# A change to a kernel

A Trainium2 kernel in raw Bass. Each change is traced through the code before it is run; then its result is given, and at the end why.

## The inputs

From the reference program:

~~~python
D_MODEL = 1024
BATCH = 1
SEQ = 256
DEPTH = 2
N_EVEN = (DEPTH + 1) // 2
N_ODD = DEPTH // 2
EPS = 1e-6
GRID_W = 64
MEM_LEN = 256
MEM_HEADS = 4
MEM_HEAD_DIM = 64
MEM_WIDTH = MEM_HEADS * MEM_HEAD_DIM
NA_HEADS = 12
NA_HEAD_DIM = 64
NA_WIDTH = NA_HEADS * NA_HEAD_DIM
NA_WIN_ROWS = 8
NA_WIN_COLS = 16
NA_QBLOCK = 16
NA_BAND = 32
GLA_HEADS = 4
GLA_DK = 96
GLA_DV = 192
GLA_KW = GLA_HEADS * GLA_DK
GLA_VW = GLA_HEADS * GLA_DV
GLA_GATE_RANK = 16
GLA_GATE_NORM = 16.0
GLA_CHUNK = 64
D_FF = 2816
N_EXPERTS = 8
TOP_K = 2
D_FF_EXPERT = 3584
MOE_BLOCK = 256
MIX_WIDTH = NA_WIDTH + MEM_WIDTH
EVEN_IN = 3 * NA_WIDTH + MEM_WIDTH
ODD_IN = 2 * GLA_KW + 2 * GLA_VW + 2 * GLA_GATE_RANK + MEM_WIDTH
kernel_name = "hybrid_natten_gla_moe_encoder"
_drawn_inputs = setup_inputs
def setup_inputs(seed: int = 0) -> dict:
    key = jax.random.key(seed)
    ks = iter(jax.random.split(key, 32))
    D = D_MODEL
    def nrm(shape, scale):
        return scale * jax.random.normal(next(ks), shape, jnp.float32)
    def gain(shape):
        return 1.0 + nrm(shape, 0.02)
    return {
        "x": nrm((BATCH, SEQ, D), 1.0),
        "mem": nrm((BATCH, MEM_LEN, D), 1.0),
        "even_norm1": gain((N_EVEN, D)),
        "even_w_in": nrm((N_EVEN, D, EVEN_IN), D ** -0.5),
        "even_rpb": nrm((N_EVEN, NA_HEADS, 2 * NA_WIN_ROWS - 1, 2 * NA_WIN_COLS - 1), 0.2),
        "even_w_out": nrm((N_EVEN, MIX_WIDTH, D), MIX_WIDTH ** -0.5),
        "even_norm2": gain((N_EVEN, D)),
        "even_w_gate": nrm((N_EVEN, D, D_FF), D ** -0.5),
        "even_w_up": nrm((N_EVEN, D, D_FF), D ** -0.5),
        "even_w_down": nrm((N_EVEN, D_FF, D), D_FF ** -0.5),
        "odd_norm1": gain((N_ODD, D)),
        "odd_w_in": nrm((N_ODD, D, ODD_IN), D ** -0.5),
        "odd_w_gk_fwd": nrm((N_ODD, GLA_GATE_RANK, GLA_KW), GLA_GATE_RANK ** -0.5),
        "odd_b_gk_fwd": nrm((N_ODD, GLA_KW), 0.1),
        "odd_w_gk_bwd": nrm((N_ODD, GLA_GATE_RANK, GLA_KW), GLA_GATE_RANK ** -0.5),
        "odd_b_gk_bwd": nrm((N_ODD, GLA_KW), 0.1),
        "odd_g_norm": gain((N_ODD, GLA_DV)),
        "odd_w_out": nrm((N_ODD, MIX_WIDTH, D), MIX_WIDTH ** -0.5),
        "odd_norm2": gain((N_ODD, D)),
        "odd_w_router": nrm((N_ODD, D, N_EXPERTS), D ** -0.5),
        "odd_w_gate": nrm((N_ODD, N_EXPERTS, D, D_FF_EXPERT), D ** -0.5),
        "odd_w_up": nrm((N_ODD, N_EXPERTS, D, D_FF_EXPERT), D ** -0.5),
        "odd_w_down": nrm((N_ODD, N_EXPERTS, D_FF_EXPERT, D), D_FF_EXPERT ** -0.5),
        "mem_norm": gain((D,)),
        "w_mem_kv": nrm((D, 2 * MEM_WIDTH), D ** -0.5),
        "final_norm": gain((D,)),
    }
def setup_inputs(seed=0):
    import zlib
    import numpy as np
    out = dict(_drawn_inputs(seed))
    spreads = {}
    factors = {'even_norm1': 2.964,
     'odd_b_gk_fwd': 17.678,
     'mem_norm': 8.0,
     'final_norm': 21.973,
     'even_norm2': 5.982,
     'odd_w_gk_fwd': 7.024,
     'odd_w_gk_bwd': 8.0,
     'odd_b_gk_bwd': 8.0,
     'odd_g_norm': 59.508,
     'odd_norm2': 8.0,
     'odd_norm1': 2.762}
    for name, (base, spread) in spreads.items():
        noise = np.random.default_rng([zlib.crc32(name.encode()), seed]).standard_normal(out[name].shape)
        drawn = base * np.exp(spread * noise) if base else spread * noise
        out[name] = __import__('jax').numpy.asarray(drawn.astype(out[name].dtype))
    for name, factor in factors.items():
        out[name] = (out[name] * factor).astype(out[name].dtype)
    return out
~~~

## The kernel

This version passes the check below. Parts that the changes do not touch are left out, as marked.

~~~python
from contextlib import ExitStack
import concourse.bass as bass
from concourse import mybir
ALU = mybir.AluOpType
ACT = mybir.ActivationFunctionType
F32 = mybir.dt.float32
F32R = mybir.dt.float32r
I32 = mybir.dt.int32
U32 = mybir.dt.uint32
AX_X = mybir.AxisListType.X
P = 128
D = 1024
T = 256
TT = T // P
KD = D // P
# ... lines 16 to 34 left out
CUT = 3
# ... lines 36 to 62 left out
BY_TOKEN = [(t, n) for t in range(TT) for n in range(2)]
BY_HALF = [(t, n) for n in range(2) for t in range(TT)]
BIAS_A, BIAS_B, BIAS_GROUPS = 4, 6, -(-GRID_W // 7)
def moe_pieces(j):
# ... lines 67 to 74 left out
    (a, i, _), (b, k, _) = found
# ... lines 76 to 124 left out
def build(nc, col, tables, shifts, x, mem, gains, rpb, gate_aug, g_norm, router, mem_kv, even_in, even_out,
          even_gate, even_up, even_down, odd_in, odd_out, exp_gate, exp_up, exp_down, out):
    with ExitStack() as ctx:
        def sb(name, shape, dt=F32):
            return ctx.enter_context(nc.sbuf_tensor(name, shape, dt))
        def sem(name):
            return ctx.enter_context(nc.semaphore(name))
        ps = ctx.enter_context(nc.psum_tensor("ps", [P, 8, 512], F32))
# ... lines 133 to 137 left out
        xt_both = sb("xt_both", [P, KD, 2 * T], F32R)
        xt_hi, xt_lo = xt_both[:, :, 0:T], xt_both[:, :, T:2 * T]
# ... lines 140 to 148 left out
        gain_of = sb("gain_of", [P, 5 * KD])
# ... lines 150 to 162 left out
        rt_gained = sb("rt_gained", [P, KD, E])
# ... lines 164 to 169 left out
        rt_sb = states[:].rearrange("p d k n -> p (d k n)")[:, 0:KD * E].rearrange("p (k e) -> p k e", k=KD)
        with nc.sbuf_tensor("memT", [P, 2, KD, T], F32R) as memT:
# ... lines 172 to 186 left out
        take(2 * KD * T - top[0])
        mem_at = top[0]
        bias = take(NA_HEADS * NDR * GRID_W).rearrange("p (x c) -> p x c", c=GRID_W)
        gain_rows = arena[0:5 * KD, mem_at:mem_at + P]
# ... lines 191 to 227 left out
        pick = take(TT * P).rearrange("p (t s) -> p t s", t=TT)
# ... lines 229 to 234 left out
        gx_hi, gx_lo = xt_hi[:, :, 0:P], xt_lo[:, :, 0:P]
        y_rows = arena[:, r_at + D:r_at + 2 * D]
        row_pick = xt_both[:, 0:TT, P:2 * P]
        y_hi, y_lo = xt_both[:, 2:4, :], xt_both[:, 4:6, :]
        def moe_raw(j):
            flat = {"raw": raw[:].rearrange("p r n -> p (r n)"),
                    "arena": arena[:, ARENA - ARENA_PLACES * HALF:ARENA],
                    "states": states[:].rearrange("p d k n -> p (d k n)")}
            at, pieces = 0, []
            for where, i, halves in moe_pieces(j):
                pieces.append((at, flat[where][:, HALF * i:HALF * (i + halves)]))
                at += HALF * halves
            return pieces
        def cum_ps(d):
            return ps[0:DK, 6 - 2 * d:8 - 2 * d, :].rearrange("p b (n c) -> p (b n) c", c=CH)
        def mixed(pair, p):
            return pair[0][:, p, :] if p < 4 else pair[1][:, (p - 4) // 2, T * (p % 2):T * (p % 2 + 1)]
        def turn_ps(i, b):
# ... lines 253 to 258 stand in the diff
            return ps[:, bank, :].rearrange("p (k t) -> p k t", k=2)[:, :, tokens]
        def out_ps(first_bank, c, t):
            return ps[:, 4 + (first_bank + 2 * c + t) % 4, :]
        top[0] = r_at
        def by_expert():
            return take(TT * E).rearrange("p (t e) -> p t e", t=TT)
        h_turned = arena[:, 0:KD * T].rearrange("p (k t) -> p k t", k=KD)
        r_logit, r_cand, r_rest, r_mask, r_past, r_place = (by_expert() for _ in range(6))
        r_one = take(2 * TT * E).rearrange("p (j t e) -> p j t e", j=2, t=TT)
        r_one1, r_one2 = r_one[:, 0], r_one[:, 1]
        r_prods = take(2 * TT * E).rearrange("p (j t e) -> p j t e", j=2, t=TT)
        r_slot = take(2 * TT).rearrange("p (j t) -> p j t", j=2)
        r_m1, r_m2, r_idx, r_gap, r_gap_exp, r_w1 = (take(TT) for _ in range(6))
        r_over, r_number, r_shift = take(E), take(E), take(E)
# ... lines 273 to 279 left out
        landed = [sem(f"landed_{r}") for r in range(RAW)]
        moe_land = [sem(f"moe_land_{q}") for q in range(MOE_SEMS)]
        hi_ready, lo_ready, slot_done = sem("hi_ready"), sem("lo_ready"), sem("slot_done")
        tables_in, rpb_in, mem_in, x_in, gain_in, gains_in, early_in = (
            sem("tables_in"), sem("rpb_in"), sem("mem_in"), sem("x_in"), sem("gain_in"), sem("gains_in"), sem("early_in"))
        gnorm_in, router_in, gate_w_in, stored = (
            sem("gnorm_in"), sem("router_in"), sem("gate_w_in"), sem("stored"))
        half_ready, zT_ones, at_zeroed = sem("half_ready"), sem("zT_ones"), sem("at_zeroed")
        sumsq_ready, eps_added, rstd_ready, gains_turned, gains_ready = (
            sem("sumsq_ready"), sem("eps_added"), sem("rstd_ready"), sem("gains_turned"), sem("gains_ready"))
        xn_ready = [sem(f"xn_ready_{t}") for t in range(TT)]
        turned, xt_hi_ready, xt_lo_ready = sem("turned"), sem("xt_hi_ready"), sem("xt_lo_ready")
        kv_copied_a, kv_copied_v = sem("kv_copied_a"), sem("kv_copied_v")
        rp_zeroed, rp_parts, bias_mm, bias_ready = sem("rp_zeroed"), sem("rp_parts"), sem("bias_mm"), sem("bias_ready")
        in0_copied_a, in0_copied_v = sem("in0_copied_a"), sem("in0_copied_v")
        scores_done, scores_max, probs_exp, probs_ready, probs_turned, probsT_ready, heads_done = (
            sem("scores_done"), sem("scores_max"), sem("probs_exp"), sem("probs_ready"),
            sem("probs_turned"), sem("probsT_ready"), sem("heads_done"))
        root_spread, root_kept, ff_scaled = sem("root_spread"), sem("root_kept"), sem("ff_scaled")
        mix_hi, mix_lo, out_bank, out_added = sem("mix_hi"), sem("mix_lo"), sem("out_bank"), sem("out_added")
        ff_rest, ff_sum, ff_silu, ff_hid, ff_hi, ff_lo, ff_bank, ff_added = (
            sem("ff_rest"), sem("ff_sum"), sem("ff_silu"), sem("ff_hid"), sem("ff_hi"), sem("ff_lo"), sem("ff_bank"), sem("ff_added"))
        in1_copied_a, in1_copied_v = sem("in1_copied_a"), sem("in1_copied_v")
        root1_spread, root1_kept, rstd2_ready, qm1_ready = (
            sem("root1_spread"), sem("root1_kept"), sem("rstd2_ready"), sem("qm1_ready"))
        gk_zeroed, zT_ready, gate_done, gate_abs, gate_exp, gate_ln, gate_ready = (
            sem("gk_zeroed"), sem("zT_ready"), sem("gate_done"), sem("gate_abs"), sem("gate_exp"),
            sem("gate_ln"), sem("gate_ready"))
        cum_done, blast_ready, decay_ready, exps_done, diff_ready, qk_ready = (
            sem("cum_done"), sem("blast_ready"), sem("decay_ready"),
# ... lines 310 to 315 stand in the diff
        sgn_ready, o_turned = sem("sgn_ready"), sem("o_turned")
        rt_ready, h_turns, h_copied_a, h_copied_v = (
            sem("rt_ready"), sem("h_turns"), sem("h_copied_a"), sem("h_copied_v"))
        dve_own = sem("dve_own")
        logits_done, gap_ready, gap_exp, masks_ready, ranks_done, units_ready = (
            sem("logits_done"), sem("gap_ready"), sem("gap_exp"), sem("masks_ready"),
            sem("ranks_done"), sem("units_ready"))
        silu_ready, hid_ready, hid_turned, hT_hi_ready, hT_lo_ready = (
            sem("silu_ready"), sem("hid_ready"), sem("hid_turned"), sem("hT_hi_ready"), sem("hT_lo_ready"))
        pick_ready, gathered, gx_hi_ready, gx_lo_ready = (
            sem("pick_ready"), sem("gathered"), sem("gx_hi_ready"), sem("gx_lo_ready"))
        slots_cleared, row_ids_in, slots_ready, slots_kept, slots_in = (
            sem("slots_cleared"), sem("row_ids_in"), sem("slots_ready"), sem("slots_kept"), sem("slots_in"))
        y_half, y_ready, slot_known, h_kept, pool_turn2 = (
            sem("y_half"), sem("y_ready"), sem("slot_known"), sem("h_kept"), sem("pool_turn2"))
        pool_turn, rows_kept, rows_known, rows_in = (
            sem("pool_turn"), sem("rows_kept"), sem("rows_known"), sem("rows_in"))
        y_hi_ready, y_lo_ready, y_spread, h_summed = (
            sem("y_hi_ready"), sem("y_lo_ready"), sem("y_spread"), sem("h_summed"))
        h_back = [sem(f"h_back_{t}") for t in range(TT)]
# ... lines 336 to 338 left out
        def _(sp):
            def put(n, src):
                if n >= RAW:
                    sp.wait_ge(lo_ready, n - RAW + 1)
                k, width = src.shape[1], src.shape[2]
                sp.dma_start(raw[:, n % RAW, 0:k * width].rearrange("p (k n) -> p k n", k=k),
                             src).then_inc(landed[n % RAW], 16)
# ... lines 346 to 392 left out
            def expert_loads(base, e, count=UNIT_SLOTS, first_unit=False):
                wg, wu, wd = (w[bass.ds(e, 1)].rearrange("e (k p) f -> p (e k) f", p=P)
                              for w in (exp_gate, exp_up, exp_down))
                src = {}
                for c in range(NC):
                    for half in range(2):
                        cols = slice(FC * c, FC * (c + 1))
                        src[moe_slot("gate", c, half)] = wg[:, 4 * half:4 * half + 4, cols]
                        src[moe_slot("up", c, half)] = wu[:, 4 * half:4 * half + 4, cols]
                        src[moe_slot("down", c, half)] = wd[:, 4 * c + 2 * half:4 * c + 2 * half + 2, :]
                for j in range(count):
# ... lines 404 to 410 left out
                    pieces = moe_raw(j)
                    k = src[j].shape[1] // len(pieces)
                    for i, (_, dst) in enumerate(pieces):
                        sp.dma_start(dst.rearrange("p (k n) -> p k n", k=k),
                                     src[j][:, k * i:k * (i + 1), :]).then_inc(moe_land[j % MOE_SEMS], 16)
# ... lines 416 to 437 left out
        def _(act):
            cut = [0]
            def high_to(last):
                while cut[0] <= last:
# ... lines 442 to 449 left out
                    act.activation(w_hi[:, n % CUT, 0:w], raw[:, n % RAW, 0:w], ACT.Copy).then_inc(hi_ready, 1)
# ... lines 451 to 454 left out
            def mean_squares(i, src, pieces):
                for t, n in pieces:
                    cols = slice(512 * n, 512 * (n + 1))
                    act.activation(xn[:, t, cols], src[:, t, cols], ACT.Square, scale=float(D) ** -0.5,
                                   accum_out=ss[:, TT * i + t, n:n + 1]).then_inc(sumsq_ready, 1)
            def turned_high(i):
                for b in range(4):
                    act.wait_ge(turned, 4 * i + b + 1)
                    for k in (2 * b, 2 * b + 1):
                        ins = act.activation((memT_hi if i == 0 else xt_hi)[:, k, :],
                                             turn_ps(i, b)[:, T * (k % 2):T * (k % 2 + 1)], ACT.Copy,
                                             scale=gain_of[:, KD * i + k:KD * i + k + 1])
                    ins.then_inc(xt_hi_ready, 1)
            def norm(i, src, tokens):
                for t in tokens:
                    k = TT * i + t
                    act.wait_ge(rstd_ready, k + 1)
                    for n in range(2):
                        cols = slice(512 * n, 512 * (n + 1))
                        act.activation(xn[:, t, cols], src[:, t, cols], ACT.Copy,
                                       scale=rstd[:, k:k + 1]).then_inc(xn_ready[t], 1)
            def exps(m):
                for a in range(2):
# ... lines 478 to 481 left out
                    for t in range(TT):
                        src = ps[:, 2 + a, T * t:T * (t + 1)] if PAIRS0[m] >= 6 else s_a[:, a, t, :]
                        act.activation(s_a[:, a, t, :], src, ACT.Exp, bias=stat[:, n, t, 0:1],
                                       accum_out=stat[:, n, t, 1:2]).then_inc(probs_exp, 1)
            def probs_high(m, a):
# ... lines 487 to 490 left out
                act.activation(pT_a[:, a].rearrange("p j q -> p (j q)"), ps[:, 4, :], ACT.Copy).then_inc(probsT_ready, 1)
            def mixed_high(m):
                act.wait_ge(heads_done, 2 * m + 2)
                act.activation(mixed((xt_hi, hT_hi), PAIRS0[m]), ps[:, 5, 0:T], ACT.Copy).then_inc(mix_hi, 1)
            act.wait_ge(mem_in, 16)
            mean_squares(0, mem_sb, BY_TOKEN)
# ... lines 497 to 500 left out
            mean_squares(1, h, BY_TOKEN)
# ... lines 502 to 506 left out
            for b in range(2):
                act.activation(mkT[:, b, :], ps[:, 4 + b, 0:T], ACT.Copy).then_inc(kv_copied_a, 1)
            def in0_copy(b):
                act.wait_ge(slot_done, S_IN0 + 2 * b + 2)
                c = IN0_BLOCKS[b]
                src = ps[:, 0, :]
                if c < 3:
                    dst, src = qkT[:, 4 * c:4 * c + 2, :], src.rearrange("p (i t) -> p i t", i=2)
                elif c == 3:
                    dst = v0[:, 0, 0:512]
                else:
                    dst, src = v0[:, :, 512:768], src.rearrange("p (t n) -> p t n", t=TT)
                act.activation(dst, src, ACT.Copy, scale=float(HEAD) ** -0.5 if c < 2 else 1.0).then_inc(in0_copied_a, 1)
# ... lines 520 to 551 left out
            def second_part(dst, bank):
                act.activation(dst.rearrange("p (j t) -> p j t", j=2), ps[:, bank:bank + 2, T:2 * T],
                               ACT.Copy).then_inc(ff_rest, 1)
            for c in range(FF_N):
# ... lines 556 to 561 left out
                if c == 0:
                    act.wait_ge(root_spread, 1)
                    act.activation(root_row, ps[:, 4, 0:T], ACT.Copy).then_inc(root_kept, 1)
# ... lines 565 to 573 left out
                act.activation(hT_hi[:, c % 2, :], hid[:, c % 2, :], ACT.Copy).then_inc(ff_hi, 1)
                high_to(ff_slot("up", c) + CUT)
            high_to(S_IN1 - 2 + CUT)
            for q, piece in enumerate(BY_TOKEN):
# ... lines 578 to 586 left out
            act.activation(root1_row, ps[:, 6, 0:T], ACT.Copy).then_inc(root1_kept, 1)
            products(I_Q + 1)
            act.activation(qg[0:DK, 0:2, :], pair_of(qg, 0), ACT.Copy, scale=float(DK) ** -0.5).then_inc(in1_copied_a, 1)
# ... lines 590 to 592 left out
            for i in range(4):
                g = glog[:, i // 2, i % 2, :]
                act.wait_ge(gate_abs, i + 1)
                act.activation(g, g, ACT.Exp, scale=-1.0).then_inc(gate_exp, 1)
# ... lines 597 to 601 left out
            act.activation(kg[0:DK, 0:2, :], pair_of(kg, 2), ACT.Copy).then_inc(in1_copied_a, 1)
# ... lines 603 to 605 left out
            for d in range(2):
                for dst, sign in ((qe, 1.0), (ke, -1.0)):
                    act.activation(dst[0:DK, d].rearrange("p (n c) -> p n c", c=CH), cum_ps(d), ACT.Exp,
                                   scale=sign).then_inc(exps_done, 1)
                act.activation(decay[0:DK, d], blast[0:DK, d], ACT.Exp).then_inc(decay_ready, 1)
            def gates_silu(c):
                products(I_G + 2 * c + 1)
                for t in range(TT):
                    ins = act.activation(sg[:, t, 384 * c:384 * (c + 1)], ps[:, 2 * c + t, 0:384], ACT.Silu,
                                         scale=rstd[:, 3 * TT + t:3 * TT + t + 1])
                ins.then_inc(in1_copied_a, 1)
            gates_silu(0)
            for d in range(2):
                act.wait_ge(kd_turned, 2 * d + 2)
                act.activation(kdt[:, d], ps[:, 4 + 2 * d:6 + 2 * d, 0:KW], ACT.Copy).then_inc(kdt_ready, 1)
# ... lines 621 to 629 left out
            def mem1_probs(p):
                for i in (16 + 2 * p, 17 + 2 * p):
# ... lines 632 to 634 left out
                    act.activation(pT_b[:, i % 2].rearrange("p j q -> p (j q)"), ps[:, 6 + i % 2, :],
                                   ACT.Copy).then_inc(probsT_ready, 1)
            def mem1_high(p):
                act.wait_ge(heads_done, 18 + 2 * p)
                act.activation(hT_hi[:, 0, T * p:T * (p + 1)], ps[:, 3, 0:T], ACT.Copy).then_inc(mix_hi, 1)
# ... lines 640 to 647 left out
            act.activation(v1[:, 0, 0:384], ps[:, 0, 0:384], ACT.Copy, scale=rstd2[:, 0:1]).then_inc(in1_copied_a, 1)
# ... lines 649 to 653 left out
            act.activation(v1[:, 0, 384:768], ps[:, 2, 0:384], ACT.Copy, scale=rstd2[:, 0:1]).then_inc(in1_copied_a, 1)
            mem1_high(1)
            high_to(I_V + 3 + CUT)
            def heads_high(b):
                act.wait_ge(o_turned, b + 1)
                act.activation(xt_hi[:, 2 * b:2 * b + 2, :],
                               ps[:, b, :].rearrange("p (k t) -> p k t", k=2), ACT.Copy).then_inc(mix_hi, 1)
            for i in range(GH):
# ... lines 662 to 664 left out
                for t in range(TT):
# ... lines 666 to 668 left out
                    act.activation(junk[:, k % 2, :], o_ps(i, t), ACT.Square, scale=rstd[:, 3 * TT + t:3 * TT + t + 1],
# ... lines 670 to 672 left out
            def h_copy(turns, dst, src):
                act.wait_ge(h_turns, turns)
                act.activation(dst, src, ACT.Copy).then_inc(h_copied_a, 1)
# ... lines 676 to 680 left out
            high_to(S_OUT1 + 2 + CUT)
            act.wait_ge(out_added, 4 + 3)
            mean_squares(4, h, [(0, 1)])
            for t in range(TT):
                cols = slice(P * t, P * (t + 1))
                h_copy(2 + t, h_turned[:, 4:6, cols], turned_ps(2, cols))
            act.wait_ge(out_added, 4 + 4)
            mean_squares(4, h, [(1, 1)])
            high_to(S_MOE - 1 + CUT)
            act.wait_ge(gap_ready, 1)
            act.activation(r_gap_exp, r_gap, ACT.Exp).then_inc(gap_exp, 1)
            def gather_high(v, b):
                act.wait_ge(gathered, v * 2 + (b + 1))
# ... lines 694 to 705 stand in the diff
                    j, n = done[0], S_MOE + done[0]
                    so_far, per_unit = moe_landed(j)
                    act.wait_ge(moe_land[j % MOE_SEMS],
                                u * per_unit + (so_far + (per_unit if j >= UNIT_SLOTS else 0)))
                    act.wait_ge(slot_done, u * UNIT_SLOTS + (n - CUT + 1))
                    for at, src in moe_raw(j):
                        ins = act.activation(w_hi[:, n % CUT, at:at + src.shape[1]], src, ACT.Copy)
                    ins.then_inc(hi_ready, 1)
                    done[0] += 1
            def first_block(u, done, j0):
                high_unit(u, done, j0 + moe_slot("gate", 0, 1) + CUT)
                act.wait_ge(slot_done, u * UNIT_SLOTS + (S_MOE + j0 + moe_slot("gate", 0, 1) + 1))
                act.activation(silu_sb[:, 0, :], ps[:, 0, :], ACT.Silu).then_inc(silu_ready, 1)
            def rest_of_unit(u, last):
                done = [moe_slot("gate", 0, 1) + CUT + 1]
                end = UNIT_SLOTS - 1 if last else UNIT_SLOTS - 1 + CUT
                def hT_high(i):
# ... lines 723 to 725 left out
                    act.activation(hT_hi[:, i % 2, :], ps[:, 4, :], ACT.Copy).then_inc(hT_hi_ready, 1)
# ... lines 727 to 742 left out
                for n in range(2):
# ... lines 744 to 748 left out
                    if last:
                        act.activation(y_hi[:, n, :], ps[:, 5 + n, :], ACT.Copy,
                                       scale=slot_wt[:, 0:1]).then_inc(y_hi_ready, 1)
                    else:
                        act.activation(y_rows[:, 512 * n:512 * (n + 1)], ps[:, 5 + n, :], ACT.Copy,
                                       scale=slot_wt[:, 0:1]).then_inc(y_ready, 1)
# ... lines 755 to 767 left out
            for n in range(2):
                cols = slice(512 * n, 512 * (n + 1))
                act.activation(xn[:, 0, cols], xn[:, 0, cols], ACT.Copy,
                               scale=rstd[:, 5 * TT:5 * TT + 1]).then_inc(xn_ready[0], 1)
        @block.gpsimd
        def _(pool):
# ... lines 774 to 794 left out
            for i in range(GH):
                pool.wait_ge(o_squared, TT * (i + 1))
                k = slice(TT * i, TT * (i + 1))
                pool.tensor_scalar(gss[:, 1, k], gss[:, 0, k], 1.0 / DV, EPS, ALU.mult, ALU.add).then_inc(o_ms, 1)
# ... lines 799 to 834 left out
        def _(dve):
# ... lines 836 to 842 left out
            def low_to(last):
                while cut[0] <= last:
# ... lines 845 to 847 left out
                    dve.tensor_tensor(w_lo[:, n % CUT, 0:w], raw[:, n % RAW, 0:w],
                                      w_hi[:, n % CUT, 0:w].bitcast(F32), ALU.subtract).then_inc(lo_ready, 1)
                    cut[0] += 1
            def products(n):
                low_to(n + CUT)
                dve.wait_ge(slot_done, n + 1)
            def add_eps(i, pieces, tokens=range(TT)):
                for t in tokens:
                    k = TT * i + t
                    dve.wait_ge(sumsq_ready, 4 * i + pieces.index((t, 1)) + 1)
                    dve.tensor_scalar(ss[:, k, 0:1], ss[:, k, 0:1], ss[:, k, 1:2], EPS, ALU.add,
                                      ALU.add).then_inc(eps_added, 1)
            def norm(i, src, tokens):
                for t in tokens:
                    k = TT * i + t
                    dve.wait_ge(rstd_ready, k + 1)
                    for n in range(2):
# ... lines 865 to 873 stand in the diff
                    dve.scalar_tensor_tensor(xn[:, t, cols], src[:, t, cols], rstd[:, k:k + 1], gain[:, cols],
                                             ALU.mult, ALU.mult).then_inc(xn_ready[t], 1)
            def turned_low(i):
                for b in range(4):
                    dve.wait_ge(xt_hi_ready, 4 * i + b + 1)
                    hi, lo = (memT_hi, memT_lo) if i == 0 else (xt_hi, xt_lo)
                    for k in (2 * b, 2 * b + 1):
                        ins = dve.scalar_tensor_tensor(lo[:, k, :], turn_ps(i, b)[:, T * (k % 2):T * (k % 2 + 1)],
                                                       gain_of[:, KD * i + k:KD * i + k + 1], hi[:, k, :].bitcast(F32),
                                                       ALU.mult, ALU.subtract)
                    ins.then_inc(xt_lo_ready, 1)
            def scores_shifted(m):
                for a in range(2):
# ... lines 887 to 900 left out
            def probs_scaled(m):
                for a in range(2):
# ... lines 903 to 906 left out
                    for t in range(TT):
                        dve.tensor_scalar(s_a[:, a, t, :], s_a[:, a, t, :], stat[:, n, t, 2:3], None,
                                          ALU.mult).then_inc(probs_ready, 1)
            def mixed_low(m):
                dve.wait_ge(mix_hi, m + 1)
                p = PAIRS0[m]
                dve.tensor_tensor(mixed((xt_lo, hT_lo), p), ps[:, 5, 0:T], mixed((xt_hi, hT_hi), p).bitcast(F32),
                                  ALU.subtract).then_inc(mix_lo, 1)
# ... lines 915 to 921 left out
            def h_copy(turns, dst, src):
                dve.wait_ge(h_turns, turns)
                dve.tensor_copy(dst, src).then_inc(h_copied_v, 1)
# ... lines 925 to 934 left out
            dve.tensor_copy(gain_of[:], ps[:, 7, 0:5 * KD]).then_inc(gains_ready, 1)
            add_eps(0, BY_TOKEN)
# ... lines 937 to 940 left out
            add_eps(1, BY_TOKEN)
# ... lines 942 to 950 left out
            for q in (64, 96):
                r0 = DR0 - q // 32 % 2
                dve.wait_ge(rp_parts, q // 32 + 1)
                dve.tensor_tensor(rp_cut[q:q + 32], rp_a[q:q + 32, :, r0:r0 + NDR], rp_cut[q:q + 32].bitcast(F32),
                                  ALU.subtract).then_inc(rp_parts, 1)
# ... lines 956 to 958 left out
            def in0_copy(b):
                dve.wait_ge(slot_done, S_IN0 + 2 * b + 2)
                c = IN0_BLOCKS[b]
                src = ps[:, 1, :].rearrange("p (i t) -> p i t", i=2)
                if c in (0, 4):
                    i0 = 2 if c == 0 else 12
                    dve.tensor_scalar(qkT[:, i0:i0 + 2, :], src, float(HEAD) ** -0.5, None, ALU.mult
# ... lines 966 to 968 left out
                else:
                    dve.tensor_copy(qkT[:, 4 * c + 2:4 * c + 4, :], src).then_inc(in0_copied_v, 1)
# ... lines 971 to 994 left out
            dve.tensor_tensor(rt_gained[:], rt_sb[:], gain_of[:, 4 * KD:5 * KD].unsqueeze(2).broadcast_to([P, KD, E]),
                              ALU.mult).then_inc(rt_ready, 1)
# ... lines 997 to 1020 left out
            for c in range(FF_N):
# ... lines 1022 to 1029 left out
                dve.tensor_tensor(gate, gate, root_row.unsqueeze(1).broadcast_to([P, 2, T]),
                                  ALU.mult).then_inc(ff_scaled, 1)
# ... lines 1032 to 1036 left out
                dve.tensor_tensor(hid[:, c % 2, :], silu_sb[:, c % 2, :], hid[:, c % 2, :],
                                  ALU.mult).then_inc(ff_hid, 1)
                dve.wait_ge(ff_hi, c + 1)
                dve.tensor_tensor(hT_lo[:, c % 2, :], hid[:, c % 2, :], hT_hi[:, c % 2, :].bitcast(F32),
                                  ALU.subtract).then_inc(ff_lo, 1)
            low_to(S_IN1 - 2 + CUT)
            for q, (t, n) in enumerate(BY_TOKEN):
# ... lines 1044 to 1049 left out
                dve.scalar_tensor_tensor(hs, ps[:, 4 + 2 * t + n, :], rstd[:, k:k + 1], hs, ALU.mult, ALU.add
                                         ).then_inc(ff_added, 1)
            turned_low(3)
            add_eps(3, BY_TOKEN)
# ... lines 1054 to 1056 left out
            dve.tensor_tensor(zT[0:2 * RANK], ps[0:2 * RANK, 4, 0:T], root1_row[0:2 * RANK], ALU.mult).then_inc(zT_ready, 1)
            dve.scalar_tensor_tensor(qm1, ps[:, 5, :].rearrange("p (i t) -> p i t", i=2), float(HEAD) ** -0.5,
                                     root1_row.unsqueeze(1).broadcast_to([P, 2, T]), ALU.mult, ALU.mult
                                     ).then_inc(qm1_ready, 1)
            dve.wait_ge(rstd_ready, 4 * TT)
            dve.tensor_tensor(rstd2[:], rstd[:, 3 * TT:4 * TT], rstd[:, 3 * TT:4 * TT], ALU.mult).then_inc(rstd2_ready, 1)
            products(I_Q + 1)
            dve.tensor_scalar(qg[0:DK, 2:4, :], ps[0:DK, 1, :].rearrange("p (h t) -> p h t", h=2), float(DK) ** -0.5,
                              None, ALU.mult).then_inc(in1_copied_v, 1)
            for i in range(4):
                g = glog[:, i // 2, i % 2, :]
                dve.wait_ge(gate_ln, i + 1)
                dve.scalar_tensor_tensor(g, ps[:, 4 + i, 0:KW], 0.0, g, ALU.min, ALU.subtract
# ... lines 1070 to 1072 left out
            for d in range(2):
# ... lines 1074 to 1076 left out
                dve.tensor_tensor(bt[0:DK, d].rearrange("p (n c) -> p n c", c=CH),
                                  blast[0:DK, d].unsqueeze(2).broadcast_to([DK, GH * NCH, CH]), cum_ps(d),
                                  ALU.subtract).then_inc(diff_ready, 1)
            dve.wait_ge(in1_copied_a, 2)
            for d in range(2):
                dve.wait_ge(kd_exp, d + 1)
                dve.tensor_tensor(bt[0:DK, d], bt[0:DK, d], kg[0:DK].rearrange("p h t -> p (h t)"),
                                  ALU.mult).then_inc(kd_ready, 1)
            for d in range(2):
                for x, (dst, src) in enumerate(((qe, qg), (ke, kg))):
                    dve.wait_ge(exps_done, 2 * d + x + 1)
                    dve.tensor_tensor(dst[0:DK, d], dst[0:DK, d], src[0:DK].rearrange("p h t -> p (h t)"),
                                      ALU.mult).then_inc(qk_ready, 1)
# ... lines 1090 to 1094 left out
            def mem1_norm(p):
                for i in (16 + 2 * p, 17 + 2 * p):
# ... lines 1097 to 1099 left out
                    for t in range(TT):
                        dve.tensor_scalar(s_b[:, i % 3, t, :], s_b[:, i % 3, t, :], stat[:, i, t, 2:3], None,
                                          ALU.mult).then_inc(probs_ready, 1)
            def mem1_low(p):
                dve.wait_ge(mix_hi, 9 + p)
                dve.tensor_tensor(hT_lo[:, 0, T * p:T * (p + 1)], ps[:, 3, 0:T],
                                  hT_hi[:, 0, T * p:T * (p + 1)].bitcast(F32), ALU.subtract).then_inc(mix_lo, 1)
# ... lines 1107 to 1113 left out
            for t in range(TT):
                sg4 = sg[:, t, :].rearrange("p (h n) -> p h n", n=DV)
                ins = dve.scalar_tensor_tensor(sg4, sg4, rstd[:, 3 * TT + t:3 * TT + t + 1],
                                               gnb.unsqueeze(1).broadcast_to([P, GH, DV]), ALU.mult, ALU.mult)
# ... lines 1118 to 1123 left out
            dve.tensor_scalar(v1[:, 1, 0:384], ps[:, 1, 0:384], rstd2[:, 1:2], None, ALU.mult).then_inc(in1_copied_v, 1)
# ... lines 1125 to 1128 left out
            dve.tensor_scalar(v1[:, 1, 384:768], ps[:, 0, 0:384], rstd2[:, 1:2], None, ALU.mult).then_inc(in1_copied_v, 1)
            mem1_low(1)
            def o_norm(i):
                c = slice(DV * i, DV * (i + 1))
                dve.wait_ge(o_rstd, i + 1)
                for t in range(TT):
                    dve.scalar_tensor_tensor(o1[:, t, c], o_ps(i, t), gss[:, 2, TT * i + t:TT * i + t + 1],
                                             sg[:, t, c], ALU.mult, ALU.mult).then_inc(o_ready, 1)
# ... lines 1137 to 1140 left out
            for i in range(GH):
# ... lines 1142 to 1147 left out
                for k in (1, 2):
                    settle()
                    for d in range(2):
                        n = k if d == 0 else 3 - k
                        f = decay[0:DK, d, NCH * i + n:NCH * i + n + 1]
                        ins = dve.scalar_tensor_tensor(st[0:DK, d, k, :], st[0:DK, d, k - 1, :], f,
                                                       STATE_PS(d, k), ALU.mult, ALU.add)
# ... lines 1155 to 1173 left out
            for b in range(3):
# ... lines 1175 to 1177 left out
                dve.tensor_tensor(xt_lo[:, 2 * b:2 * b + 2, :], ps[:, b, :].rearrange("p (k t) -> p k t", k=2),
                                  xt_hi[:, 2 * b:2 * b + 2, :].bitcast(F32), ALU.subtract).then_inc(mix_lo, 1)
# ... lines 1180 to 1196 left out
            def first_of_largest(src, m, cand, idx, onehot):
                mark(dve.tensor_reduce(m, src, AX_X, ALU.max))
                settle()
                mark(dve.tensor_tensor(cand, src, over_e(m), ALU.is_equal))
                settle()
                mark(dve.scalar_tensor_tensor(cand, cand, -100.0, over_t(i8), ALU.mult, ALU.add))
# ... lines 1203 to 1211 left out
            mark(dve.scalar_tensor_tensor(r_rest, r_one1, NEG, r_logit, ALU.mult, ALU.add))
# ... lines 1213 to 1215 left out
            mark(dve.tensor_tensor(r_gap, r_m2, r_m1, ALU.subtract))
            settle()
            dve.wait_ge(rstd_ready, 5 * TT)
            dve.tensor_tensor(r_gap, r_gap, rstd[:, 4 * TT:5 * TT], ALU.mult).then_inc(gap_ready, 1)
# ... lines 1220 to 1225 left out
            dve.tensor_tensor(slot_pair[:, 1, :, 1], r_gap_exp, slot_pair[:, 0, :, 1], ALU.mult).then_inc(slots_ready, 1)
            dve.wait_ge(ranks_done, 1)
            dve.wait_ge(masks_ready, 1)
            mark(dve.scalar_tensor_tensor(r_cand, ps[:, 1, 0:TT * E].rearrange("p (t e) -> p t e", t=TT), 1.0,
                                          r_mask, ALU.add, ALU.mult))
# ... lines 1231 to 1233 left out
            for t in range(TT):
                k = 4 * TT + t
                dve.tensor_scalar(pick[:, t, :], iota, u_slot[:, t, 0:1], rstd[:, k:k + 1], ALU.is_equal, ALU.mult
                                  ).then_inc(pick_ready, 1)
            def gather_low(v, b):
                dve.wait_ge(gx_hi_ready, v * 2 + (b + 1))
                dve.tensor_tensor(gx_lo[:, 4 * b:4 * b + 4, :],
                                  ps[:, 2 + b, :].rearrange("p (k t) -> p k t", k=4),
                                  gx_hi[:, 4 * b:4 * b + 4, :].bitcast(F32), ALU.subtract
                                  ).then_inc(gx_lo_ready, 1)
            dve.wait_ge(ranks_done, 2)
            mark(dve.tensor_scalar(r_over, ps[:, 0, 0:E], float(P), None, ALU.is_gt))
            settle()
            mark(dve.tensor_tensor_scan(r_number, const("ones")[:, 0:E], r_over, 0.0, ALU.mult, ALU.add))
            settle()
            for j in range(3):
                mark(dve.scalar_tensor_tensor(r_sel[:, j, :], r_number, float(j + 1), r_over,
                                              ALU.is_equal, ALU.mult))
            settle()
            mark(dve.tensor_tensor(r_prod, r_sel, i8.unsqueeze(1).broadcast_to([P, 3, E]), ALU.mult))
            mark(dve.tensor_copy(unit_f[:, 0:1], r_number[:, E - 1:E]))
            settle()
# ... lines 1256 to 1269 stand in the diff
                    dve.wait_ge(hi_ready, u * UNIT_SLOTS + (n + 1))
                    for at, src in moe_raw(done[0]):
                        cols = slice(at, at + src.shape[1])
                        ins = dve.tensor_tensor(w_lo[:, n % CUT, cols], src,
                                                w_hi[:, n % CUT, cols].bitcast(F32), ALU.subtract)
                    ins.then_inc(lo_ready, 1)
                    done[0] += 1
            def hidden_product(u, j0, c):
                dve.wait_ge(slot_done, u * UNIT_SLOTS + (S_MOE + j0 + moe_slot("up", c, 1) + 1))
# ... lines 1279 to 1287 stand in the diff
            settle()
            mark(dve.tensor_scalar(r_shift, r_shift, float(E - 2), float(P), ALU.add, ALU.mult))
            settle()
            mark(dve.tensor_tensor(r_past, r_past, over_t(r_shift), ALU.mult))
            settle()
            mark(dve.tensor_tensor(r_place, r_place, r_past, ALU.add))
            settle()
            mark(dve.tensor_tensor(r_prods, r_one, r_place.unsqueeze(1).broadcast_to([P, 2, TT, E]), ALU.mult))
            settle()
            mark(dve.tensor_reduce(r_slot, r_prods, AX_X, ALU.add))
            settle()
            dve.tensor_copy(slot_of[:], r_slot).then_inc(slots_ready, 1)
            dve.memset(ss[:, TT * 5:TT * 6, :], 0.0).then_inc(y_ready, 1)
            up_end = moe_slot("up", 0, 1) + CUT
            low_unit(0, begun, up_end)
# ... lines 1303 to 1305 left out
            def rest_of_unit(u, last):
                done = [up_end + 1]
                end = UNIT_SLOTS - 1 if last else UNIT_SLOTS - 1 + CUT
                def hT_low(i):
                    dve.wait_ge(hT_hi_ready, u * NC + (i + 1))
                    dve.tensor_tensor(hT_lo[:, i % 2, :], ps[:, 4, :], hT_hi[:, i % 2, :].bitcast(F32),
                                      ALU.subtract).then_inc(hT_lo_ready, 1)
                for c in range(1, NC):
                    low_unit(u, done, min(moe_slot("gate", c, 1) + CUT, end))
                    hT_low(c - 1)
                    if c < NC - 1:
                        low_unit(u, done, moe_slot("up", c, 1) + CUT)
# ... lines 1318 to 1337 left out
                low_unit(u, done, UNIT_SLOTS - 2)
                hT_low(NC - 1)
                if last:
                    low_unit(u, done, end)
                else:
                    gather_low(u + 1, 0)
                    low_unit(u, done, UNIT_SLOTS - 1)
                    gather_low(u + 1, 1)
                    low_unit(u, done, end)
                    low_unit(u, done, UNIT_SLOTS + up_end)
# ... lines 1348 to 1351 left out
            for n in range(2):
                dve.wait_ge(y_hi_ready, n + 1)
                dve.scalar_tensor_tensor(y_lo[:, n, :], ps[:, 5 + n, :], slot_wt[:, 0:1], y_hi[:, n, :].bitcast(F32),
                                         ALU.mult, ALU.subtract).then_inc(y_lo_ready, 1)
# ... lines 1356 to 1362 left out
            for t in range(TT):
                cols = slice(512 * t, 512 * (t + 1))
                add_eps(5, BY_HALF, range(t, t + 1))
                dve.tensor_tensor(xn[:, 0, cols], h[:, 0, cols], gain[:, cols], ALU.mult).then_inc(xn_ready[0], 1)
            dve.wait_ge(rstd_ready, 5 * TT + 2)
            for n in range(2):
                cols = slice(512 * n, 512 * (n + 1))
                dve.scalar_tensor_tensor(xn[:, 1, cols], h[:, 1, cols], rstd[:, 5 * TT + 1:5 * TT + 2], gain[:, cols],
                                         ALU.mult, ALU.mult).then_inc(xn_ready[1], 1)
        @block.tensor
        def _(pe):
# ... lines 1374 to 1382 left out
            xt = (xt_hi, xt_lo)
            hT = (hT_hi, hT_lo)
            def turn(i):
                norms = i if i < 2 else i - 1
                for t in range(TT):
                    for k in range(KD):
# ... lines 1389 to 1398 left out
            def project(n0, groups, fresh=None, bank_done=None, halves=range(2), before_last=None, second=(),
                        left=tokens_of, last_in=0):
                for half in halves:
# ... lines 1402 to 1406 left out
                    for g, (dst, form, tok, cols) in enumerate(groups):
                        if before_last is not None and half == last_in and g == len(groups) - 1:
                            before_last()
                        for k4 in range(4):
# ... lines 1411 to 1415 left out
                            ins = mul3(dst, a, b, k == 0 and g not in second, k == KD - 1, shared=bool(second))
# ... lines 1417 to 1477 left out
            pe.transpose(ps[:, 7, 0:5 * KD], gain_rows, ident[0:5 * KD, 0:5 * KD]).then_inc(gains_turned, 1)
# ... lines 1479 to 1599 left out
            for c in range(FF_N + 1):
                if c < FF_N:
                    for kind in ("gate", "up"):
                        n = ff_slot(kind, c)
                        w = slot(n, KD)
# ... lines 1605 to 1607 left out
                        for j in range(2):
                            for k in range(KD):
# ... lines 1610 to 1613 left out
                                pe.matmul(dst, whi, xt_both[:, k], start=(k == 0), stop=False,
                                          skip_group_check=True)
                                ins = pe.matmul(dst[:, T:2 * T], wlo, xt_hi[:, k], start=False, stop=(k == KD - 1),
# ... lines 1617 to 1620 left out
                if c >= 1:
# ... lines 1622 to 1628 left out
                    for t in range(TT):
                        for half in range(2):
# ... lines 1631 to 1635 left out
                            if i == FF_N - 1 and (t, half) != BY_TOKEN[-1]:
                                ins.then_inc(ff_bank, 1)
                    ins.then_inc(slot_done, 1)
            for t in range(TT):
                for k in range(KD):
# ... lines 1641 to 1811 left out
            def router_products(t, ks, copied):
                pe.wait_ge(h_copied_a, copied)
                pe.wait_ge(h_copied_v, copied)
                for k in ks:
                    ins = pe.matmul(ps[:, t, 0:E], h_turned[:, k, tok[t]], rt_gained[:, k, :],
                                    start=(k == 0), stop=(k == KD - 1))
                return ins
            def first_of_router():
                pe.wait_ge(rt_ready, 1)
                for t in range(TT):
                    router_products(t, range(0, 4), 1)
                turn_h(0, range(4, 8), 4 + 3).then_inc(h_turns, 1)
            project_out(0, range(2), fresh=[(mix_lo, 12), (mix_lo, 13)], before_last=lambda: turn_heads(2))
            project_out(1, range(1))
            turn_h(0, range(0, 4), 4 + 1)
            turn_h(1, range(0, 4), 4 + 2).then_inc(h_turns, 1)
            project_out(1, range(1, 2), before_last=first_of_router, last_in=1)
# ... lines 1829 to 1848 stand in the diff
            pe.wait_ge(units_ready, 1)
            n_more = pe.value_load(unit_i[0:1, 0:1], min_val=0, max_val=3)
            gx = (gx_hi, gx_lo)
            def unit(u, last):
                def cut_slot(j, k):
                    pe.wait_ge(lo_ready, u * UNIT_SLOTS + (S_MOE + j + 1))
                    return [a[:, (S_MOE + j) % CUT, :].rearrange("p (k n) -> p k n", k=k) for a in (w_hi, w_lo)]
                def hidden(kind, c):
                    for half in range(2):
                        if kind == "gate" and c == 0:
                            pe.wait_ge(gx_lo_ready, u * 2 + (half + 1))
                        w = cut_slot(moe_slot(kind, c, half), 4)
                        for k4 in range(4):
                            k = 4 * half + k4
                            ins = mul3(ps[:, 2 * (c % 2) + (kind == "up"), :], part(gx, k), part(w, k4),
                                       k == 0, k == KD - 1)
# ... lines 1865 to 1960 left out
~~~

## The check

Each version is built for the chip and then run in the instruction-level simulator with its race detector on. The run must end, and the outputs must be finite and agree with the reference within bounds. A version can fail by a data race, a semaphore race, a deadlock, NaN or inf, wrong values, a read of memory that it has not written, or a refusal by the build. The simulator fills memory that was never written with NaN and refuses most reads of bytes that still belong to an earlier tile. The race detector takes semaphore waits and drains, with what follows from them, as order. Queue order serves between TensorE's matmuls and transposes, except in the row-tile case below; on another engine it does not order a compute instruction's write after an earlier compute instruction's read, whatever the distance. It also counts as data races, when nothing orders them, two engines on one PSUM bank and 32-partition quadrant, reads included; two matmuls from different row tiles of one tiling mode into one bank and quadrant; and two Pool instructions in which different Q7 cores both read or both write the same 16 partitions, the cores being counted from each operand's start partition. A wait on an engine's compute instruction covers its earlier compute instructions. Most reads of SBUF or PSUM bytes last written under another tensor's name are refused, padding included.

## Change 1, to the kernel above

~~~diff
--- before.py
+++ after.py
@@ -253,6 +253,8 @@
             return ps[:, b + 2 if i == 2 else b, :]
         def out0_ps(c, t):
             return ps[:, (0, 1, 6, 7)[2 * c + t], :]
+        def pair_ps(k):
+            return ps[:, (2, 5, 3, 6)[k // 2], P * (k % 2):P * (k % 2 + 1)]
         def o_ps(i, t):
             return ps[:, 6 + i % 2, DV * t:DV * (t + 1)]
         def turned_ps(bank, tokens):
@@ -310,6 +312,7 @@
             sem("exps_done"), sem("diff_ready"), sem("qk_ready"))
         kd_exp, kd_ready, kd_turned, kdt_ready = (
             sem("kd_exp"), sem("kd_ready"), sem("kd_turned"), sem("kdt_ready"))
+        first_gathered, first_hi = sem("first_gathered"), sem("first_hi")
         state_done, states_ready, at_done, at_ready, o_done, o_squared, o_ms, o_rstd, o_ready = (
             sem("state_done"), sem("states_ready"), sem("at_done"), sem("at_ready"), sem("o_done"),
             sem("o_squared"), sem("o_ms"), sem("o_rstd"), sem("o_ready"))
@@ -694,12 +697,16 @@
                 act.activation(gx_hi[:, 4 * b:4 * b + 4, :],
                                ps[:, 2 + b, :].rearrange("p (k t) -> p k t", k=4),
                                ACT.Copy).then_inc(gx_hi_ready, 1)
+            def gained_high(k):
+                return act.activation(gx_hi[:, k, :], pair_ps(k), ACT.Copy,
+                                      scale=gain_of[:, 4 * KD + k:4 * KD + k + 1])
             for b in range(2):
+                act.wait_ge(first_gathered, b + 1)
+                gained_high(4 * b)
+                gained_high(4 * b + 1).then_inc(first_hi, 1)
                 act.wait_ge(gathered, b + 1)
-                for k in range(4 * b, 4 * b + 4):
-                    ins = act.activation(gx_hi[:, k, :], ps[:, 2 + b, P * (k % 4):P * (k % 4 + 1)], ACT.Copy,
-                                         scale=gain_of[:, 4 * KD + k:4 * KD + k + 1])
-                ins.then_inc(gx_hi_ready, 1)
+                gained_high(4 * b + 2)
+                gained_high(4 * b + 3).then_inc(gx_hi_ready, 1)
             act.wait_ge(units_ready, 1)
             def high_unit(u, done, last):
                 while done[0] <= last:
@@ -865,9 +872,9 @@
                         cols = slice(512 * n, 512 * (n + 1))
                         dve.tensor_scalar(xn[:, t, cols], src[:, t, cols], rstd[:, k:k + 1], None, ALU.mult
                                           ).then_inc(xn_ready[t], 1)
-            def norm_gained(i, src):
+            def norm_gained(i, src, pieces):
                 dve.wait_ge(gain_in, 16 * (i - 3))
-                for t, n in BY_TOKEN:
+                for t, n in pieces:
                     cols = slice(512 * n, 512 * (n + 1))
                     k = TT * i + t
                     dve.wait_ge(rstd_ready, k + 1)
@@ -1256,14 +1263,18 @@
             mark(dve.tensor_reduce(unit_f[:, 1:4], r_prod, AX_X, ALU.add))
             settle()
             dve.tensor_copy(unit_i[:], unit_f).then_inc(units_ready, 1)
+            def gained_low(k):
+                return dve.scalar_tensor_tensor(gx_lo[:, k, :], pair_ps(k),
+                                                gain_of[:, 4 * KD + k:4 * KD + k + 1], gx_hi[:, k, :].bitcast(F32),
+                                                ALU.mult, ALU.subtract)
+            for b in range(2):
+                dve.wait_ge(first_hi, b + 1)
+                gained_low(4 * b)
+                gained_low(4 * b + 1)
+                dve.wait_ge(gx_hi_ready, b + 1)
+                gained_low(4 * b + 2)
+                gained_low(4 * b + 3).then_inc(gx_lo_ready, 1)
             low_to(S_MOE - 1 + CUT)
-            for b in range(2):
-                dve.wait_ge(gx_hi_ready, b + 1)
-                for k in range(4 * b, 4 * b + 4):
-                    ins = dve.scalar_tensor_tensor(gx_lo[:, k, :], ps[:, 2 + b, P * (k % 4):P * (k % 4 + 1)],
-                                                   gain_of[:, 4 * KD + k:4 * KD + k + 1], gx_hi[:, k, :].bitcast(F32),
-                                                   ALU.mult, ALU.subtract)
-                ins.then_inc(gx_lo_ready, 1)
             def low_unit(u, done, last):
                 while done[0] <= last:
                     n = S_MOE + done[0]
@@ -1279,9 +1290,14 @@
                 dve.wait_ge(silu_ready, u * NC + ((NC if j0 else 0) + c + 1))
                 dve.tensor_tensor(hid[:, c % 2, :], silu_sb[:, c % 2, :], ps[:, 2 * (c % 2) + 1, :],
                                   ALU.mult).then_inc(hid_ready, 1)
-            norm_gained(4, h)
             begun = [CUT]
+            low_unit(0, begun, CUT)
+            norm_gained(4, h, BY_TOKEN[:2])
             low_unit(0, begun, 1 + CUT)
+            norm_gained(4, h, BY_TOKEN[2:3])
+            low_unit(0, begun, 2 + CUT)
+            norm_gained(4, h, BY_TOKEN[3:])
+            low_unit(0, begun, 3 + CUT)
             mark(dve.tensor_tensor(r_shift, r_number, i8, ALU.subtract))
             mark(dve.tensor_scalar(r_past, u_slot, float(P) - 0.5, None, ALU.is_gt))
             mark(dve.scalar_tensor_tensor(r_place, over_t(i8), float(P), u_slot, ALU.mult, ALU.add))
@@ -1829,20 +1845,24 @@
             router_products(0, range(4, 8), 2)
             turn_h(1, range(4, 8), 4 + 4).then_inc(h_turns, 1)
             router_products(1, range(4, 8), 3).then_inc(logits_done, 1)
-            for _ in range(9):
-                pe.matmul(ps[:, 4, :], xt_hi[:, 0, 0:P], xt_both[:, 0, :], start=True, stop=True)
+            def unread_products(count):
+                for _ in range(count):
+                    pe.matmul(ps[:, 4, :], xt_hi[:, 0, 0:P], xt_both[:, 0, :], start=True, stop=True)
+            unread_products(12)
             pe.wait_ge(masks_ready, 1)
             before, ones = const("before"), const("ones")
             pe.matmul(ps[:, 1, 0:E], before, r_mask[:, 0, :], start=True, stop=True)
             for dst, second in ((ps[:, 1, E:2 * E], before), (ps[:, 0, 0:E], ones)):
                 pe.matmul(dst, ones, r_mask[:, 0, :], start=True, stop=False)
                 pe.matmul(dst, second, r_mask[:, 1, :], start=False, stop=True).then_inc(ranks_done, 1)
+            unread_products(4)
             def gather(b):
                 pe.wait_ge(pick_ready, 2)
                 for k in range(4 * b, 4 * b + 4):
                     for t in range(TT):
-                        ins = pe.matmul(ps[:, 2 + b, P * (k % 4):P * (k % 4 + 1)], h[:, t, P * k:P * (k + 1)],
-                                        pick[:, t, :], start=(t == 0), stop=(t == 1))
+                        ins = pe.matmul(pair_ps(k), h[:, t, P * k:P * (k + 1)], pick[:, t, :], start=(t == 0), stop=(t == 1))
+                    if k % 4 == 1:
+                        ins.then_inc(first_gathered, 1)
                 ins.then_inc(gathered, 1)
             for b in range(2):
                 gather(b)
~~~

### Trace

**Step 1. The diff, hunk by hunk.**
- `pair_ps(k)`: 128-column views; k=0,1 bank 2, k=2,3 bank 5, k=4,5 bank 3, k=6,7 bank 6.
- Semaphores `first_gathered`, `first_hi`.
- ACT: `gained_high` reads `pair_ps`, writes `gx_hi`; half of each b signals `first_hi`, the other half `gx_hi_ready`.
- `norm_gained` takes `pieces`.
- DVE: `gained_low` in two halves; `low_to(S_MOE - 1 + CUT)` now follows it.
- DVE: four `low_unit(0, begun, ...)` calls interleaved with three `norm_gained` calls, lows reaching 3+CUT.
- PE: 12 unread products instead of 9, four more after the ranks, gather into `pair_ps`, `first_gathered` at k%4==1.

**Step 2. Counts of the new semaphores.** In `gather(0)`, k=0 and k=1 each run t=0,1; at k=1 the t=1 matmul carries `first_gathered` to 1. k=2,3 follow and the last matmul takes `gathered` to 1. In `gather(1)`, k=5 gives 2 and k=7 gives `gathered` 2. ACT waits `first_gathered >= b + 1`, then `gathered >= b + 1`. `first_hi` gets one increment per b, on `gained_high(4 * b + 1)`; DVE waits b+1. `gx_hi_ready` and `gx_lo_ready` still reach 2, so later formulas such as `v * 2 + (b + 1)` hold. Each semaphore has one incrementing engine, in increasing order, with no clear printed.

**Step 3. Can ACT, DVE and PE meet in one bank?** The Trainium skill's PSUM page says that two engines on one bank and quadrant collide, reads against reads included.
- PE fills bank 2 (k=0,1), signals, and moves to bank 5. ACT reads bank 2 only after `first_gathered` 1. PE does not return to it in the gather.
- DVE reads bank 2 after `first_hi` 1, which covers ACT's k=0 as well as k=1. ACT then reads bank 5 after `gathered` 1, while PE is on bank 3.
- DVE reads bank 5 after `gx_hi_ready` 1. ACT next wants bank 3 after `first_gathered` 2, while PE writes bank 6. ACT reads bank 6 after `gathered` 2; DVE follows behind `first_hi` 2 and `gx_hi_ready` 2.

At no point do two engines hold one bank. In the old layout four k shared a bank, so an early read would have collided; moving the second pair to banks 5 and 6 is what permits it.

**Step 4. Accumulation bits.** Each `pair_ps(k)` group opens with `start=(t == 0)` and closes with t=1 before the next group in that bank begins. Clearing the bank's bits at k=1 hurts nothing, since k=0 is complete and its data stays.

**Step 5. Were banks 5 and 6 still being read when PE writes them?** Their last printed users are `out_ps`, banks 4 to 7, which feed h. PE's `gather` waits `pick_ready` 2. `pick` takes `rstd` of norm 4, which needs the squares ACT makes after `out_added, 4 + 4`. Thus all eight additions are over before the first gather matmul. Older `o_ps` reads in bank 6 precede the out projection that overwrote that bank. Banks 2 and 3 held turned h; `router_products(1, range(4, 8), 3)` waits for three copies on ACT and three on DVE first. The source of `out_added` is left out, but its use as the gate for reading h fixes its meaning.

**Step 6. Who uses these banks next?** `hidden` for c=0 uses banks 0 and 1, for c=1 banks 2 and 3. PE reads `gx` in half 0 only after `gx_lo_ready` 1 and in half 1 after 2, and the second value covers every `gained_low`, each of which followed its ACT read. Banks 5 and 6 return as y outputs, `ps[:, 5 + n, :]`, far later in the unit. Bank 0 and bank 1 rank reads on DVE (`r_over`, `r_cand`) stand before `gained_low` on DVE's queue, so `gx_lo_ready` covers them too.

**Step 7. The extra unread products: do they read bytes being replaced?** They read `xt_hi[:, 0, 0:P]`, which is `gx_hi[:, 0]`, and `xt_both[:, 0, :]`, which includes `gx_lo[:, 0]`. The four new ones stand before `gather` on PE. ACT's first write to `gx_hi` waits on `first_gathered`, and a wait on PE's later matmul covers its earlier ones. DVE's `gx_lo` write follows via `first_hi`. The bytes were written as `mix` and already read by the out projection. The output is bank 4, whose out addition was finished before the older nine would be safe; `turn_h(1, range(4, 8), 4 + 4)` carries the 4+4 count ahead of them. `row_pick` lies in the same rows; its writer is left out and belongs to the final summing.

**Step 8. Later gathers.** `gather_high` and `gather_low` for v≥1 still read `ps[:, 2 + b, :]`. Does PE's later gather use the changed `gather(b)`? That one multiplies raw h and needs `gain_of`, whereas `gather_high` applies no gain, so its source is the gained `xn`. The later PE code is left out; the changed `gather` would not fit it even before the change.

**Step 9. Does moving `low_to(S_MOE - 1 + CUT)` deadlock?** It now runs after DVE has waited for `first_hi` and `gx_hi_ready`. ACT's `high_to(S_MOE - 1 + CUT)` comes before `gap_ready`, and DVE passed `gap_exp`-dependent work already, so ACT was not stuck there. PE's gather needs `pick_ready`, `masks_ready` and nothing of `lo_ready` beyond the out slots. PE's first `cut_slot` wants S_MOE+1, already made. No cycle.

**Step 10. The interleaved lows.** `begun` is 3. `low_unit(0, begun, 3)` handles j=3: ACT's hi for j=3 waits `slot_done` S_MOE+1, PE's slot 0, needing `lo_ready` S_MOE+1, already made. j=4 needs slot 1. j=5 and 6 need PE slots 2 and 3; slot 3 needs the low of j=3. ACT's `first_block` reaches j=4, then `silu` waits for slot 1 only, and `rest_of_unit` starts at `done` 5. Nothing printed there needs a DVE product before j=5 and 6.

Formerly norms preceded lows and j=5,6 followed `slots_ready`. Could SP hold the loads of j=5 or 6 behind `xn_ready` or `slots_ready`? SP's order is partly left out; printed waits in `put` are on `lo_ready` alone, and `lo_ready` is only earlier now. Later, `low_unit(0, begun, up_end)` finds `begun` at 7; if `up_end` is 6 it does nothing, and the `while` tolerates it. `rest_of_unit` restarts at `up_end + 1`, 7, which matches provided the up half has index 3, as `moe_slot` order suggests.

**Step 11. Norm pieces and operands.** `BY_TOKEN[:2]`, `[2:3]`, `[3:]` are (0,0),(0,1); (1,0); (1,1): all four once. `gain_in` 16 is re-waited harmlessly. `gained_low` has one PSUM tensor, a `[P,1]` scalar and an SBUF tensor, legal on VectorE. The arithmetic equals the removed loops. The unmarked instructions do not alter `settle`'s counts, which go by `mark`.

**Step 12. Weighing.** No printed line yields a race, a stale read or a wrong number. The riskiest new access is the gather write to banks 5 and 6, closed by `pe.wait_ge(pick_ready, 2)`. What remains open is SP's unseen load order against lows j=5 and 6, a possible deadlock. The forecast is a pass.

Verdict before the run: it passes the check (chance of passing: 85 in 100).

### Result

The version passed the check.

## Why change 1 passed

A near version failed with a data race:

~~~text
PsumBankConflict: PSUM bank conflict (core 0): Activation READ(ps) and the earlier PE WRITE(ps) both use PSUM bank 2, partitions 0-31, and nothing orders them: the earlier instruction is PE instruction #2682 and engine Activation is only synchronized with PE instructions through #2678.
Prior Instruction I-7178 :  PE Matmult out=[dt.float32@ps_set+1408:[[4096, 128], [1, 128]]] in=[dt.float32@arena_set+2176:[[13464, 128], [1, 128]], dt.float32@h_set+1408:[[2048, 128], [1, 128]]] start_tensor_calc=False stop_tensor_calc=True tile_size=(128, 128) tile_position=(0, 0)  update:S[gathered]++1
[cut]
~~~

From that version to this one:

~~~diff
--- before.py
+++ after.py
@@ -254,4 +254,6 @@
         def out0_ps(c, t):
             return ps[:, (0, 1, 6, 7)[2 * c + t], :]
+        def pair_ps(k):
+            return ps[:, (2, 5, 3, 6)[k // 2], P * (k % 2):P * (k % 2 + 1)]
         def o_ps(i, t):
             return ps[:, 6 + i % 2, DV * t:DV * (t + 1)]
@@ -697,5 +699,5 @@
                                ACT.Copy).then_inc(gx_hi_ready, 1)
             def gained_high(k):
-                return act.activation(gx_hi[:, k, :], ps[:, 2 + k // 4, P * (k % 4):P * (k % 4 + 1)], ACT.Copy,
+                return act.activation(gx_hi[:, k, :], pair_ps(k), ACT.Copy,
                                       scale=gain_of[:, 4 * KD + k:4 * KD + k + 1])
             for b in range(2):
@@ -1263,5 +1265,5 @@
             dve.tensor_copy(unit_i[:], unit_f).then_inc(units_ready, 1)
             def gained_low(k):
-                return dve.scalar_tensor_tensor(gx_lo[:, k, :], ps[:, 2 + k // 4, P * (k % 4):P * (k % 4 + 1)],
+                return dve.scalar_tensor_tensor(gx_lo[:, k, :], pair_ps(k),
                                                 gain_of[:, 4 * KD + k:4 * KD + k + 1], gx_hi[:, k, :].bitcast(F32),
                                                 ALU.mult, ALU.subtract)
@@ -1859,6 +1861,5 @@
                 for k in range(4 * b, 4 * b + 4):
                     for t in range(TT):
-                        ins = pe.matmul(ps[:, 2 + b, P * (k % 4):P * (k % 4 + 1)], h[:, t, P * k:P * (k + 1)],
-                                        pick[:, t, :], start=(t == 0), stop=(t == 1))
+                        ins = pe.matmul(pair_ps(k), h[:, t, P * k:P * (k + 1)], pick[:, t, :], start=(t == 0), stop=(t == 1))
                     if k % 4 == 1:
                         ins.then_inc(first_gathered, 1)
~~~

The easiest place to break was ACT's early read. `first_gathered` reaches 1 on the k=1, t=1 matmul while PE still has k=2 and k=3 to write; ACT then runs `gained_high(0)` and `gained_high(1)`.

The line that keeps this right is `return ps[:, (2, 5, 3, 6)[k // 2], P * (k % 2):P * (k % 2 + 1)]`. It puts k=0,1 in bank 2 and k=2,3 in bank 5, then k=4,5 in bank 3 and k=6,7 in bank 6.

The near version had `ps[:, 2 + k // 4, ...]`, so k=0 to 3 shared bank 2. Its message names an Activation read of bank 2 and PE instruction #2682. That write is at `ps_set+1408`, which is 2 × 512 + 384, bank 2 at column 128 × 3, so k=3. It carries `S[gathered]++1`. ACT was synchronized only through #2678, and four matmuls later is #2682: two each for k=2 and k=3. So #2678 fits the k=1 matmul that carries `first_gathered`.

The rule is in the message and on the Trainium skill's PSUM page: two engines must not access one bank and 32-partition quadrant together, even at different columns.

On a chip. No chip run of this version is shown, and a pass in the simulator leaves that open.

The trace in hindsight. Step 3 decided it: it walked the four banks and said that in the old layout "an early read would have collided", which the near version's run bears out.

Step 10 is false at "`lo_ready` is only earlier now". `low_to(S_MOE - 1 + CUT)` moved behind the `gained_low` loop, so those increments come later in DVE's order, as step 9 itself states; the lows of j=3 to 6 do come earlier.

Left-out lines carry parts of steps 5 and 7 (`turn_h`, what feeds `out_added`), 8 (the later gather), 10 (`moe_slot`, SP's order) and 11 (`settle`). The pass settles step 12's open doubt about a deadlock over j=5 and 6, in the simulator.

To carry over. When a signal is moved into the middle of a matmul loop so that another engine can read early, check that the matmuls after the signal write other PSUM banks or quadrants, not merely other columns, unless they are ordered after that read.
